# A change to a kernel

A Trainium2 kernel in Tile for eight cores. Each change is traced through the code before it is run; then its result is given, and at the end why.

## The inputs

From the reference program:

~~~python
D_MODEL = 1024
BATCH = 1
SEQ = 1024
DEPTH = 2
N_META = 16
BLOCK = 128
WINDOW = 128
A_HEADS = 8
A_KV_HEADS = 2
A_HEAD_DIM = 64
A_WIDTH = A_HEADS * A_HEAD_DIM
B_HEADS = 8
B_NOPE_DIM = 64
B_ROPE_DIM = 32
B_V_DIM = 64
B_WIDTH = B_HEADS * B_V_DIM
Q_LORA_RANK = 256
KV_LORA_RANK = 128
MIX_WIDTH = A_WIDTH + B_WIDTH
IN_SIZES = (A_WIDTH, A_KV_HEADS * A_HEAD_DIM, A_KV_HEADS * A_HEAD_DIM, A_WIDTH,
            Q_LORA_RANK, KV_LORA_RANK, B_ROPE_DIM, B_WIDTH)
IN_WIDTH = 2 * A_WIDTH + 2 * A_KV_HEADS * A_HEAD_DIM + Q_LORA_RANK + KV_LORA_RANK + B_ROPE_DIM + B_WIDTH
N_BUCKETS = 32
MAX_DISTANCE = 128
ROPE_THETA = 10000.0
EPS = 1e-6
kernel_name = "hymba_swa_mla_hybrid_encoder"
_drawn_inputs = setup_float32
def setup_float32(seed: int = 0) -> dict:
    key = jax.random.key(0)
    ks = jax.random.split(key, 16)
    f32 = jnp.float32
    nrm = lambda k, s, sc: jax.random.normal(k, s, f32) * sc
    gain = lambda k, s: 1.0 + 0.1 * jax.random.normal(k, s, f32)
    return {
        "x": nrm(ks[0], (BATCH, SEQ, D_MODEL), 1.0),
        "meta_tokens": nrm(ks[1], (N_META, D_MODEL), 1.0),
        "rel_bias_table": nrm(ks[2], (N_BUCKETS, A_HEADS), 0.5),
        "norm_in": gain(ks[3], (DEPTH, D_MODEL)),
        "w_in": nrm(ks[4], (DEPTH, D_MODEL, IN_WIDTH), D_MODEL ** -0.5),
        "sink_a": nrm(ks[5], (DEPTH, A_HEADS), 0.5),
        "norm_q_lat": gain(ks[6], (DEPTH, Q_LORA_RANK)),
        "w_uq": nrm(ks[7], (DEPTH, Q_LORA_RANK, B_HEADS * (B_NOPE_DIM + B_ROPE_DIM)), Q_LORA_RANK ** -0.5),
        "norm_kv_lat": gain(ks[8], (DEPTH, KV_LORA_RANK)),
        "w_ukv": nrm(ks[9], (DEPTH, KV_LORA_RANK, B_HEADS * (B_NOPE_DIM + B_V_DIM)), KV_LORA_RANK ** -0.5),
        "norm_out_a": gain(ks[10], (DEPTH, A_WIDTH)),
        "norm_out_b": gain(ks[11], (DEPTH, B_WIDTH)),
        "w_out": nrm(ks[12], (DEPTH, MIX_WIDTH, D_MODEL), MIX_WIDTH ** -0.5),
        "norm_final": gain(ks[13], (D_MODEL,)),
    }
def setup_float32(seed=0):
    import zlib
    import numpy as np
    out = dict(_drawn_inputs(seed))
    spreads = {}
    factors = {'sink_a': 8.0}
    for name, (base, spread) in spreads.items():
        noise = np.random.default_rng([zlib.crc32(name.encode()), seed]).standard_normal(out[name].shape)
        drawn = base * np.exp(spread * noise) if base else spread * noise
        out[name] = __import__('jax').numpy.asarray(drawn.astype(out[name].dtype))
    for name, factor in factors.items():
        out[name] = (out[name] * factor).astype(out[name].dtype)
    return out
def setup_inputs():
    return {k: jnp.asarray(v).astype(jnp.bfloat16) for k, v in setup_float32(0).items()}
~~~

## The kernel

This version passes the check below. Parts that the changes do not touch are left out, as marked.

~~~python
import numpy as np
import ml_dtypes
import concourse.bass as bass
from concourse import mybir
BF = mybir.dt.bfloat16
F32 = mybir.dt.float32
AF = mybir.ActivationFunctionType
OP = mybir.AluOpType
AX = mybir.AxisListType
ALL = [list(range(8))]
EPS = 1e-6
CORES = ("core_a", "core_b", "hbm")
# ... lines 13 to 47 left out
def _rope(scale):
# ... lines 49 to 56 left out
    return (np.concatenate([c, c, -s, s], 0) * scale).astype(np.float32)
def kernel(tc, ins, outs):
    nc = tc.nc
    out = outs[0]
    from contextlib import ExitStack
    with ExitStack() as ctx:
        cst = ctx.enter_context(tc.sbuf_pool(name="cst", bufs=1))
        wk = ctx.enter_context(tc.sbuf_pool(name="wk", bufs=2))
        w1 = ctx.enter_context(tc.sbuf_pool(name="w1", bufs=1))
        wop = ctx.enter_context(tc.sbuf_pool(name="wop", bufs=2))
        wcp = ctx.enter_context(tc.sbuf_pool(name="wcp", bufs=4))
        sm = ctx.enter_context(tc.sbuf_pool(name="sm", bufs=4))
        psp = ctx.enter_context(tc.psum_pool(name="psp", bufs=2))
        drp = ctx.enter_context(tc.tile_pool(name="drp", bufs=1, space=bass.MemoryType.DRAM))
        ctx.enter_context(tc.manual_schedule())
        def PS(tag):
            return psp.tile([128, 512], F32, name=tag, tag=tag)
        nc.scalar.preload_act_table_set("natural_log_exp_and_others")
        def open_layer():
# ... lines 76 to 83 stand in the diff
        KV = cst.tile([128, 10, 260], BF, name="KV")
        KA0 = cst.tile([128, 8, 130], BF, name="KA0")
        bufs0 = open_layer()
        pid_g = nc.gpsimd.partition_id()
        ident_d = nc.inline_tensor(_perms(), name="ident_c")
# ... lines 89 to 91 left out
        cid = cst.tile([128, 264], BF, name="cid")
        nc.sync.dma_start(out=cid[:], in_=ident_d[:, :])
        ident, flip, swap2 = cid[:, 0:128], cid[:, 128:256], cid[:, 256:264]
        gr = cst.tile([16, 128], BF, name="gr")
# ... lines 96 to 98 left out
        m_sb = w1.tile([2, 1024], BF, name="m_sb", tag="gate")
        nc.sync.dma_start(out=m_sb[:], in_=ins["meta_tokens"][:, :])
        wA, wB, wC, wD, wE, wO = {}, {}, {}, {}, {}, {}
        dmas = {}
        eng = nc.sync
        def load_a(l):
            w = ins["w_in"][l].rearrange("(k p) c -> p k c", p=128)
            wA[l] = cst.tile([128, 8, 448], BF, name=f"wA{l}")
            dmas["A", l] = [eng.dma_start(out=wA[l][:, 0:4, 0:416], in_=w[:, 0:4, 1280:1696]),
# ... lines 108 to 121 left out
        def after(insts, other):
            for i in insts:
                tc.add_manual_dep(i.ins, other.ins.name,
                                  mybir.DependencyInfo(mybir.DependencyClass.Sync, mybir.DependencyReason.DATA),
                                  reason="keep the DMA queues clear for an exchange")
# ... lines 127 to 131 left out
        wuq, wukv = {}, {}
# ... lines 133 to 142 left out
        for nm, r0, r1 in (("norm_q_lat", 0, 4), ("norm_kv_lat", 4, 6), ("norm_out_a", 6, 14), ("norm_out_b", 14, 22)):
# ... lines 144 to 151 left out
        for par in range(2):
# ... lines 153 to 156 left out
        ones = cst.tile([128, 128], BF, name="ones")
# ... lines 158 to 176 left out
        for gi, g0 in enumerate((0, 3, 6)):
            n = min(3, 8 - g0)
            ps = PS("nat" if gi < 2 else "ps")
            for k in range(g0, g0 + n):
                o = (k - g0) * 130
                nc.tensor.matmul(ps[:, o:o + 128], lhsT=x_sb[:, k * 128:(k + 1) * 128], rhs=ident, start=True, stop=True)
            for k in range(g0, g0 + n):
                o = (k - g0) * 130
                nc.tensor.matmul(ps[:, o + 128:o + 130], lhsT=m_sb[0:2, k * 128:(k + 1) * 128], rhs=ident[0:2, 0:2],
                                 start=True, stop=True)
            p3 = ps[:, 0:n * 130].rearrange("p (a t) -> p a t", t=130)
            nc.scalar.copy(h0[:, g0:g0 + n, :], p3)
            nc.vector.tensor_tensor(u0[:, g0:g0 + n, :], h0[:, g0:g0 + n, :], gin[:, 0, g0:g0 + n].unsqueeze(2).broadcast_to([128, n, 130]), op=OP.mult)
        for g0 in (0, 4):
            nc.scalar.activation(sq0[:, g0:g0 + 4, :], h0[:, g0:g0 + 4, :], AF.Square)
        nc.gpsimd.memset(KV[:, 0, :], 0.0)
        nc.gpsimd.memset(KV[:, 9, :], 0.0)
        KMt = cst.tile([128, 128], BF, name="KMt")
        nc.gpsimd.memset(KMt[:], 0.0)
        nc.gpsimd.memset(KMt[96:97, 0:16], 1.0)
        QM = cst.tile([128, 2, 2, 4], BF, name="QM")
        nc.gpsimd.memset(QM[:], 0.0)
        VA = cst.tile([128, 9, 128], BF, name="VA")
        kpad = [[cst.tile([128, 402], BF, name=f"kpad{kv}{par}") for par in range(2)] for kv in range(2)]
        swap_a(0)
        nc.gpsimd.memset(VA[:, 0:8, 64:128], 1.0)
        nc.gpsimd.memset(VA[:, 8, :], 0.0)
        nc.gpsimd.memset(VA[0:16, 8, 64:128], 1.0)
        for kv in range(2):
            for par in range(2):
# ... lines 207 to 213 stand in the diff
            nc.scalar.copy(gall[:], g2[:, 0:22])
            gq_ = gall[:, 0:4].rearrange("p (l k) -> p l k", l=2)
            for l in range(2):
                wuq[l] = cst.tile([128, 2, 128], BF, name=f"wuq{l}")
                wukv[l] = cst.tile([128, 128], BF, name=f"wukv{l}")
            for l in range(2):
                nc.scalar.activation(wukv[l][:], wukv_raw[:, l], AF.Copy, scale=gall[:, 4 + l:5 + l])
                for k in range(2):
                    g = gq_[:, l, k:k + 1]
                    nc.scalar.activation(wuq[l][:, k, 0:96], wuq_raw[:, l, k, :], AF.Copy, scale=g)
            for l in range(2):
                nc.vector.tensor_copy(wuq[l][:, :, 96:112], wuq[l][:, :, 80:96])
                nc.vector.tensor_copy(wuq[l][:, :, 112:128], wuq[l][:, :, 64:80])
            for part in range(2):
                nc.vector.tensor_copy(gam[:, :, part * 4:part * 4 + 4],
                                      gall[:, 6 + part * 8:14 + part * 8].rearrange("p (l k) -> p l k", l=2))
        bias = cst.tile([128, 8, 402], BF, name="bias")
        biasm = cst.tile([8, 2, 146], BF, name="biasm")
        def bias_vec():
            vec_d = drp.tile([8, NVEC], BF, name="vec_d")
            vec = w1.tile([8, NVEC], BF, name="vec", tag="P")
            for i, c0 in enumerate(range(0, NVEC, 512)):
                c1 = min(NVEC, c0 + 512)
                ps = PS("pv")
                nc.tensor.matmul(ps[0:8, 0:c1 - c0], lhsT=tab[:], rhs=oneh[:, c0:c1], start=True, stop=True)
                nc.scalar.copy(vec[:, c0:c1], ps[0:8, 0:c1 - c0])
            return vec_d, vec
        def bias_tables(vec_d, vec):
            d = [nc.sync.dma_start(out=vec_d[:], in_=vec[:])]
            vt = vec_d[:, :].tensor
            def toep(off, np_, width):
                return bass.AP(vt, off, [[1, np_], [NVEC, 8], [1, width]])
            off_prev = (pid_s == 0) * (SEG3 - SEG2) + SEG2
            off_next = (pid_s == 7) * (SEG3 - SEG2 - 256) + (SEG2 + 256)
            off_meta = (SEG2 - 143) - ((pid_s >= 1) + (pid_s >= 2)) * 128
            nc.sync.dma_start(out=bias[:, :, 16:144], in_=toep(off_prev, 128, 128))
            nc.sync.dma_start(out=bias[:, :, 144:272], in_=toep(SEG2 + 128, 128, 128))
            nc.sync.dma_start(out=bias[:, :, 272:400], in_=toep(off_next, 128, 128))
            nc.sync.dma_start(out=bias[:, :, 0:16], in_=toep(off_meta, 128, 16))
            for par in range(2):
                for i2 in range(2):
                    off = (SEG2 + 254 + (i2 * 2 + par) * NVEC) - pid_s * 2
                    nc.sync.dma_start(out=biasm[par * 4 + i2 * 2:par * 4 + i2 * 2 + 2, :, 0:144],
                                      in_=bass.AP(vt, off, [[1, 2], [4 * NVEC, 2], [1, 144]]))
            return d
        def rsq(out_ap, in_ap, scale, tmp, eps=EPS):
            nc.scalar.activation(tmp, in_ap, AF.Ln, bias=eps, scale=scale)
# ... lines 261 to 268 stand in the diff
                    nc.tensor.matmul(psC[:, j * 130:(j + 1) * 130], lhsT=wA[l][:, k, j * 128:(j + 1) * 128], rhs=u[:, k, :],
                                     start=(k == 0), stop=(k == 7))
            csq = wk.tile([128, 3, 130], BF, name="csq", tag="csq")
            nc.scalar.activation(csq[:], psC[:, 0:390].rearrange("p (a t) -> p a t", t=130), AF.Square)
            psM = PS("pa")
            for k in range(8):
                nc.tensor.matmul(psM[:, 0:130], lhsT=ones[:], rhs=sq[:, k, :], start=(k == 0), stop=(k == 7))
            r = wk.tile([128, 130], F32, name="r", tag="r")
            tmp = wk.tile([128, 130], F32, name="tmp", tag="tmp")
            rsq(r[:], psM[:, 0:130], 1.0 / 1024, tmp[:])
            ee = wk.tile([128, 130], F32, name="ee", tag="ee")
            nc.vector.tensor_scalar(ee[:], psM[:, 0:130], EPS / 1024, EPS * EPS, op0=OP.mult, op1=OP.add)
            psR = PS("pa")
            for k in range(8):
                nc.tensor.matmul(psR[:, 0:130], lhsT=wA[l][:, k, 320:448], rhs=u[:, k, :], start=(k == 0), stop=(k == 7))
            psN = PS("nat")
            nc.tensor.matmul(psN[:, 0:130], lhsT=ones[:], rhs=csq[:, 0, :], start=True, stop=False)
            nc.tensor.matmul(psN[:, 0:130], lhsT=ones[:], rhs=csq[:, 1, :], start=False, stop=True)
            nc.tensor.matmul(psN[:, 130:260], lhsT=twos[:], rhs=csq[:, 2, :], start=True, stop=True)
            csr = wk.tile([128, 130], F32, name="csr", tag="csr")
            v = w1.tile([128, 2, 130], F32, name="v", tag="v")
            f = w1.tile([128, 2, 130], F32, name="f", tag="f")
            krt = wk.tile([128, 130], F32, name="krt", tag="krt")
            kr = wk.tile([128, 130], BF, name="kr", tag="kr")
            r8 = wk.tile([128, 130], F32, name="r8", tag="r8")
            nc.vector.scalar_tensor_tensor(v[:], psN[:, 0:260].rearrange("p (a t) -> p a t", t=130), 1.0 / 256,
                                           ee[:].unsqueeze(1).broadcast_to([128, 2, 130]), op0=OP.mult, op1=OP.add)
            rsq(f[:], v[:], 1.0, v[:], eps=0.0)
            nc.vector.tensor_tensor(csr[64:128], ropek[64:128], r[64:128], op=OP.mult)
            nc.vector.tensor_tensor(krt[64:128], psR[64:128, 0:130], csr[64:128], op=OP.mult)
            nc.vector.tensor_tensor(kr[64:96], krt[64:96], krt[96:128], op=OP.add)
            mine = w1.tile([128, 3, 130], BF, name="mine", tag="mine")
            nc.vector.tensor_tensor(mine[:, 0:2], psC[:, 0:260].rearrange("p (a t) -> p a t", t=130),
                                    f[:, 0:1, :].broadcast_to([128, 2, 130]), op=OP.mult)
            sent = nc.vector.tensor_tensor(mine[:, 2], psC[:, 260:390], f[:, 1], op=OP.mult)
# ... lines 304 to 309 stand in the diff
                    nc.tensor.matmul(psK[:, j * 130:(j + 1) * 130], lhsT=wB[l][:, k, j * 128:(j + 1) * 128], rhs=u[:, k, :],
                                     start=(k == 0), stop=(k == 7))
            mine2 = w1.tile([128, 2, 130], BF, name="mine2", tag="mine2")
            nc.vector.tensor_tensor(mine2[:], psK[:, 0:260].rearrange("p (a t) -> p a t", t=130),
                                    r[:].unsqueeze(1).broadcast_to([128, 2, 130]), op=OP.mult)
            inc2 = cc.remote_dma_broadcast_einops(KV[:, 1:9], mine2[:].rearrange("p a t -> p (a t)"), remote_sem=s2,
                                                  repeat="R p f -> S p R f")
            nc.vector.tensor_scalar_mul(r8[:], r[:], 0.125)
            cc.wait_inc(s1, inc1, acquire=[G1[:], KA[64:96]])
            QA = w1.tile([128, 4, 130], BF, name="QA", tag="QA")
            for g0 in (0, 2):
                ps = PS("ps")
                for j in range(2):
                    for k in range(8):
                        nc.tensor.matmul(ps[:, j * T:(j + 1) * T], lhsT=wC[l][:, k, (g0 + j) * 128:(g0 + j + 1) * 128],
                                         rhs=u[:, k, 0:T], start=(k == 0), stop=(k == 7))
# ... lines 326 to 344 stand in the diff
                        for k in range(8):
                            nc.tensor.matmul(ps[:, j * T:(j + 1) * T], lhsT=wt[:, k, c:c + 128], rhs=u[:, k, 0:T],
# ... lines 347 to 367 stand in the diff
            grp = ((0, 3), (3, 6), (6, 8))
            def prep_k(i):
                s0, s1_ = grp[i]
                n = s1_ - s0
                ps = PS("nat")
                nc.tensor.matmul(ps[:, 0:n * 130], lhsT=wukv[l][:], rhs=G1[:, s0:s1_, 260:390], start=True, stop=True)
                nc.scalar.copy(KA[0:64, s0:s1_, :], ps[0:64, 0:n * 130].rearrange("p (a t) -> p a t", t=130))
            def prep_q(i):
                s0, s1_ = grp[i]
                n = s1_ - s0
                ps = PS("ps")
                for k in range(2):
                    nc.tensor.matmul(ps[:, 0:n * 130], lhsT=wuq[l][:, k, :], rhs=G1[:, s0:s1_, k * 130:(k + 1) * 130],
                                     start=(k == 0), stop=(k == 1))
                p3 = ps[:, 0:n * 130].rearrange("p (a t) -> p a t", t=130)
                nc.scalar.activation(QB[0:64, s0:s1_, :], p3[0:64], AF.Copy, scale=96.0 ** -0.5)
# ... lines 384 to 403 stand in the diff
            cc.wait_inc(s2, inc2, acquire=[KV[:, 1:9]])
            for kv in range(2):
                src = slice(kv * 64, kv * 64 + 64)
                for par in range(2):
                    dst = slice(par * 64, par * 64 + 64)
                    kp = kpad[kv][par]
                    nc.gpsimd.tensor_copy(kp[dst, 16:400].rearrange("p (a t) -> p a t", t=128), KV[src, bass.ds(pid_g, 3), 0:128])
                    nc.gpsimd.tensor_copy(kp[dst, 0:16].rearrange("p (a t) -> p a t", t=2), KV[src, 1:9, 128:130])
            nc.gpsimd.tensor_copy(bias[:, :, 400:401], snk_b[:, l, :].unsqueeze(2))
            vband = w1.tile([128, 400], BF, name="vband", tag="vband")
            nc.gpsimd.tensor_copy(vband[:, 16:400].rearrange("p (a t) -> p a t", t=128), KV[:, bass.ds(pid_g, 3), 130:258])
            nc.gpsimd.tensor_copy(vband[:, 0:16].rearrange("p (a t) -> p a t", t=2), KV[:, 1:9, 258:260])
            if not last:
                km = [w1.tile([128, 146], BF, name=f"km{kv}", tag=f"km{kv}") for kv in range(2)]
                vm = w1.tile([128, 144], BF, name="vm", tag="vm")
                for kv in range(2):
                    for par in range(2):
                        pr = slice(par * 64, par * 64 + 64)
                        nc.gpsimd.tensor_copy(QM[pr, kv, par, :].rearrange("p (a t) -> p a t", t=2), QA[pr, kv * 2:kv * 2 + 2, 128:130])
                        src = slice(kv * 64, kv * 64 + 64)
                        nc.gpsimd.tensor_copy(km[kv][pr, 16:144], KV[src, 1, 0:128])
                        nc.gpsimd.tensor_copy(km[kv][pr, 0:16].rearrange("p (a t) -> p a t", t=2), KV[src, 1:9, 128:130])
                nc.gpsimd.tensor_copy(vm[:, 16:144], KV[:, 1, 130:258])
                nc.gpsimd.tensor_copy(vm[:, 0:16].rearrange("p (a t) -> p a t", t=2), KV[:, 1:9, 258:260])
                nc.gpsimd.memset(km[0][:, 144:146], 0.0)
# ... lines 429 to 456 stand in the diff
                    PTs[c] = wk.tile([128, 9, 256], BF, name="PT", tag="PT")
                ps = PS("ps")
                js = range(2 * p, min(9, 2 * p + 2))
                for i, j in enumerate(js):
                    kk = KA[0:97, j, 0:128] if j < 8 else KMt[0:97, :]
                    nc.tensor.matmul(ps[:, i * 256:(i + 1) * 256], lhsT=kk, rhs=QB[0:97, 2 * c:2 * c + 2, 0:128], start=True, stop=True)
                n = len(js)
                nc.scalar.activation(PTs[c][:, js[0]:js[0] + n, :], ps[:, 0:n * 256].rearrange("p (a t) -> p a t", t=256), AF.Exp)
# ... lines 465 to 479 stand in the diff
                    n = 512 if i < 2 else 16
                    kk = KA[0:96, 4 * i:4 * i + 4, 0:128] if i < 2 else KMt[0:96, 0:16]
                    nc.tensor.matmul(ps[0:16, 0:n], lhsT=qm[0:96], rhs=kk, start=True, stop=True)
                    nc.vector.reduce_max(mxa[0:16, 8, i:i + 1], ps[0:16, 0:n], axis=AX.X)
                    yield
                nm = sm.tile([128, 2], BF, name="nm", tag="nm")
                nc.vector.tensor_reduce(nm[0:16, 0:1], mxa[0:16, 8, :], axis=AX.X, op=OP.max, negate=True)
                ps = PS("pa")
                nc.tensor.matmul(ps[:, 0:16], lhsT=nm[0:16, 0:1].broadcast_to([16, 128]), rhs=ident[0:16, 0:16], start=True, stop=True)
                lag.append(lambda ps=ps: nc.scalar.copy(qm[96:97], ps[96:97, 0:16]))
                yield
                yield
                PTq = w1.tile([128, 9, 16], BF, name="PTq", tag="PTq")
                ps = PS("pa")
                for j in range(9):
                    kk = KA[0:97, j, 0:128] if j < 8 else KMt[0:97, :]
                    nc.tensor.matmul(ps[:, j * 16:(j + 1) * 16], lhsT=kk, rhs=qm[0:97], start=True, stop=True)
                lag.append(lambda ps=ps: nc.scalar.activation(PTq[:], ps[:, 0:144].rearrange("p (a t) -> p a t", t=16), AF.Exp))
                yield
                yield
                po = PS("pa")
                for j in range(9):
                    nc.tensor.matmul(po[:, 0:16], lhsT=VA[:, j, :], rhs=PTq[:, j, :], start=(j == 0), stop=(j == 8))
                def fin_():
# ... lines 504 to 510 stand in the diff
            YA = w1.tile([128, 4, 130], BF, name="YA", tag="YA")
            P = w1.tile([128, 8, 402], BF, name="P", tag="P")
            nmx = w1.tile([128, 8], F32, name="nmx", tag="nmx")
            den = w1.tile([128, 8], F32, name="den", tag="den")
            rden = w1.tile([128, 8], F32, name="rden", tag="rden")
            V2 = w1.tile([100, 4, 2, 2, 64], BF, name="V2", tag="V2")
            PTAs, dgs = {}, {}
            def a_vals():
                ps = PS("pa")
                for i in range(4):
                    nc.tensor.matmul(ps[0:100, i * 128:(i + 1) * 128], lhsT=vband[:, i * 100:(i + 1) * 100], rhs=ident, start=True, stop=True)
                def c_():
                    nc.scalar.copy(V2[:, :, :, 0, :], ps[0:100, :].rearrange("p (a b c) -> p a b c", a=4, b=2))
                    nc.gpsimd.tensor_copy(V2[:, :, :, 1, :], V2[:, :, :, 0, :])
                lag.append(c_)
            def a_logits(h):
                kv = h // 4
                ps = PS("pa")
                nc.tensor.matmul(ps[:, 0:401], lhsT=QA[:, h // 2, 0:128], rhs=kpad[kv][h % 2][:, 0:401], start=True, stop=False)
                nc.tensor.matmul(ps[:, 0:401], lhsT=flip, rhs=bias[:, h, 0:401], start=False, stop=True)
                nc.vector.tensor_reduce(nmx[:, h:h + 1], ps[:, 0:401], axis=AX.X, op=OP.max, negate=True)
                lag.append(lambda: nc.scalar.activation(P[:, h, 0:401], ps[:, 0:401], AF.Exp, bias=nmx[:, h:h + 1],
                                                        accum_out=den[:, h:h + 1]))
            def a_den(kv):
                hs = slice(kv * 4, kv * 4 + 4)
                nc.vector.reciprocal(rden[:, hs], den[:, hs])
                dgs[kv] = wk.tile([128, 4, 128], BF, name="dg", tag="dg")
                nc.gpsimd.tensor_tensor(dgs[kv][:], ident.unsqueeze(1).broadcast_to([128, 4, 128]),
# ... lines 539 to 548 left out
            def a_pv(kv):
                po = PS("pa")
# ... lines 551 to 559 left out
            def a_meta():
# ... lines 561 to 578 left out
                def c2(ps=ps):
                    for kv in range(2):
                        nc.scalar.activation(Pm[:, kv, 0:145], ps[0:8, kv * 146:kv * 146 + 145], AF.Exp, bias=nmm[:, kv:kv + 1],
                                             accum_out=dm[:, kv:kv + 1])
# ... lines 583 to 599 left out
                po = PS("pa")
# ... lines 601 to 604 left out
                def c3():
                    for kv in range(2):
                        for par in range(2):
                            pr = slice(par * 64, par * 64 + 64)
                            nc.vector.tensor_copy(YA[pr, kv * 2:kv * 2 + 2, 128:130],
                                                  po[pr, kv * 8 + par * 4:kv * 8 + par * 4 + 4].rearrange("p (a t) -> p a t", t=2))
                lag.append(c3)
                yield
            def window():
                for op, h in ((a_vals, None), (a_logits, 0), (a_logits, 1), (a_logits, 2), (a_logits, 3), (a_logits, 4), (a_logits, 5),
                              (a_den, 0), (a_logits, 6), (a_trans, 0), (a_logits, 7), (a_trans, 1), (a_trans, 2), (a_den, 1), (a_trans, 3),
                              (a_trans, 4), (a_pv, 0), (a_trans, 5), (a_trans, 6), (a_trans, 7), (None, None), (a_pv, 1)):
                    if op is None:
                        yield
                    elif h is None:
                        op()
                        yield
                    else:
                        op(h)
                        if op is not a_den:
                            yield
            def both(a, b, wait=0):
                live = [a, b]
                n = 0
                while live:
                    for g in list(live):
                        if g is b and n < wait:
                            continue
                        if next(g, "end") == "end":
# ... lines 634 to 666 stand in the diff
                        S(c, p)
                    if c > 0:
                        V(c - 1, p)
                    if c + 2 < 4 and p < 4:
# ... lines 671 to 683 stand in the diff
                load_x(1, wC, "C", 0, 512, "wC")
                load_x(1, wD, "D", 768, 1280, "wD")
                load_x(1, wE, "E", 1696, 2208, "wE")
                after(dmas["C", 1], fin)
            else:
                load_o(1)
                after(dmas["O", 1], sent)
# ... lines 691 to 716 stand in the diff
        u1 = wk.tile([128, 8, 130], BF, name="u", tag="u")
        sq1 = w1.tile([128, 8, 130], BF, name="sq", tag="sq")
        swap_a(1)
        pso = [PS(t) for t in ("nat", "nat", "ps", "ps", "pv", "pv", "pa")]
        for mt in range(7):
            for e in range(4):
                nc.tensor.matmul(pso[mt][:, 0:130], lhsT=wO[0][:, e, mt * 128:(mt + 1) * 128], rhs=YG[:, e, :], start=(e == 0), stop=False)
        norm_b()
        pso.append(PS("pa"))
        for mt in range(8):
            for e in (range(4, 8) if mt < 7 else range(8)):
                nc.tensor.matmul(pso[mt][:, 0:130], lhsT=wO[0][:, e, mt * 128:(mt + 1) * 128], rhs=YG[:, e, :],
                                 start=(mt == 7 and e == 0), stop=(e == 7))
            nc.vector.tensor_tensor(h1[:, mt, :], pso[mt][:, 0:130], h0[:, mt, :], op=OP.add)
            nc.scalar.activation(u1[:, mt, :], h1[:, mt, :], AF.Copy, scale=gin[:, 1, mt:mt + 1])
            nc.scalar.activation(sq1[:, mt, :], h1[:, mt, :], AF.Square)
        bufs1 = open_layer()
        late = {}
        def more_pool():
            late["hb"] = w1.tile([128, 8, 128], BF, name="hb", tag="G1")
            nc.gpsimd.tensor_copy(late["hb"][:], h1[:, :, 0:128])
        YG, norm_b = layer(1, u1, sq1, True, bufs1, more_pool)
        hb = late["hb"]
        gfin = w1.tile([128, 1024], BF, name="gfin", tag="ez")
        gf = ins["norm_final"][:]
        nc.sync.dma_start(out=gfin[:], in_=bass.AP(gf.tensor, gf.offset, [[0, 128], [1, 1024]]))
        pf = [PS("nat"), PS("nat")]
        sq2 = cst.tile([128, 2], F32, name="sq2")
        junk = w1.tile([128, 512], BF, name="junk", tag="VM")
        for hf in range(2):
# ... lines 747 to 753 left out
        for hf in range(2):
# ... lines 755 to 761 left out
        of = w1.tile([128, 1024], BF, name="of", tag="QB")
        for hf in range(2):
# ... lines 764 to 766 left out
        with tc.collective(replica_groups=ALL, shared_outs=[FO[:]], sems=1) as cc:
            (s4,) = cc.sems
            inc = cc.remote_dma_broadcast_einops(FO[:], of[:], remote_sem=s4, repeat="R p f -> S p R f")
            cc.wait_inc(s4, inc, acquire=[FO[:]])
# ... lines 771 to 773 left out
~~~

## The check

Each version is built for the chip and then run in the instruction-level simulator with its race detector on. The run must end, and the outputs must be finite and agree with the reference within bounds. A version can fail by a data race, a semaphore race, a deadlock, NaN or inf, wrong values, a read of memory that it has not written, or a refusal by the build. The simulator fills memory that was never written with NaN and refuses most reads of bytes that still belong to an earlier tile. Tile gives a tile its slot at its first write; tiles of one tag take their slots in the order in which the code first writes them, while other ready work may be reordered; a deadlock over slots is found when the kernel is built.

## Change 1, to the kernel above

~~~diff
--- before.py
+++ after.py
@@ -76,8 +76,9 @@
             b = {}
             b["G1"] = w1.tile([128, 8, 390], BF, name="G1", tag="G1")
             b["KA"] = KA0
-            b["YB"] = w1.tile([128, 8, 130], BF, name="YB", tag="YB")
-            cm = tc.collective(replica_groups=ALL, shared_outs=[b["G1"][:], b["KA"][64:96], KV[:, 1:9], b["YB"][0:64]], sems=3)
+            b["YR"] = w1.tile([128, 8, 64], BF, name="YR", tag="YR")
+            b["YBm"] = w1.tile([64, 8, 2], BF, name="YBm", tag="YBm")
+            cm = tc.collective(replica_groups=ALL, shared_outs=[b["G1"][:], b["KA"][64:96], KV[:, 1:9], b["YR"][:], b["YBm"][:]], sems=4)
             b["cm"] = cm
             b["cc"] = cm.__enter__()
             return b
@@ -207,7 +208,7 @@
                 nc.gpsimd.memset(kpad[kv][par][(1 - par) * 64:(1 - par) * 64 + 64, :], 0.0)
                 nc.gpsimd.memset(kpad[kv][par][par * 64:par * 64 + 64, 400:402], 0.0)
         gall = cst.tile([128, 22], F32, name="gall")
-        gam = cst.tile([128, 2, 8], F32, name="gam")
+        gam = cst.tile([128, 2, 8], BF, name="gam")
         def small_weights():
             g2 = PS("pv")
             nc.tensor.matmul(g2[:, 0:22], lhsT=gr2[:], rhs=ident[0:22, 0:22], start=True, stop=True)
@@ -261,8 +262,8 @@
             nc.scalar.activation(out_ap, tmp, AF.Exp, scale=-0.5)
         def layer(l, u, sq, last, b, more_pool):
             T = 128 if last else 130
-            cc, G1, KA, YB = b["cc"], b["G1"], b["KA"], b["YB"]
-            s1, s2, s3 = cc.sems
+            cc, G1, KA, YR, YBm = b["cc"], b["G1"], b["KA"], b["YR"], b["YBm"]
+            s1, s2, s3, s4 = cc.sems
             psC = PS("nat")
             for j in range(3):
                 for k in range(8):
@@ -304,6 +305,9 @@
             inc1 = cc.remote_dma_broadcast_einops(G1[:], mine[:].rearrange("p a t -> p (a t)"), remote_sem=s1,
                                                   repeat="R p f -> S p R f")
             inc1 += cc.remote_dma_broadcast_einops(KA[64:96], kr[64:96, :], remote_sem=s1, repeat="R p f -> S p R f")
+            if l == 0:
+                small_weights()
+                vd = bias_vec()
             psK = PS("ps")
             for j in range(2):
                 for k in range(8):
@@ -326,19 +330,17 @@
                 nc.vector.tensor_tensor(QA[:, g0:g0 + 2, 0:T], ps[:, 0:2 * T].rearrange("p (a t) -> p a t", t=T),
                                         r8[:, 0:T].unsqueeze(1).broadcast_to([128, 2, T]), op=OP.mult)
             if l == 0:
-                small_weights()
-                vd = bias_vec()
+                after(bias_tables(*vd), sent)
                 load_x(0, wD, "D", 768, 1280, "wD")
                 load_x(0, wE, "E", 1696, 2208, "wE")
-                after(dmas["D", 0], sent)
-                bias_tables(*vd)
                 load_o(0)
             z = w1.tile([128, 8, T], BF, name="z", tag="z")
             ez = w1.tile([128, 8, T], F32, name="ez", tag="ez")
             gate = w1.tile([128, 8, T], BF, name="gate", tag="gate")
-            def gates():
-                for g0, n in ((0, 3), (3, 1), (4, 3), (7, 1)):
-                    wt = wD[l] if g0 < 4 else wE[l]
+            def gates(part):
+                w0 = part * 4
+                wt = wE[l] if part else wD[l]
+                for g0, n in ((w0, 3), (w0 + 3, 1)):
                     ps = PS("pa")
                     for j in range(n):
                         c = (g0 + j) % 4 * 128
@@ -347,21 +349,22 @@
                                              start=(k == 0), stop=(k == 7))
                         if j < n - 1:
                             yield
-                    nc.vector.tensor_tensor(z[:, g0:g0 + n, :], ps[:, 0:n * T].rearrange("p (a t) -> p a t", t=T),
-                                            r[:, 0:T].unsqueeze(1).broadcast_to([128, n, T]), op=OP.mult)
+                    lag.append(lambda ps=ps, g0=g0, n=n: nc.vector.tensor_tensor(
+                        z[:, g0:g0 + n, :], ps[:, 0:n * T].rearrange("p (a t) -> p a t", t=T),
+                        r[:, 0:T].unsqueeze(1).broadcast_to([128, n, T]), op=OP.mult))
                     yield
-                    if g0 in (3, 7):
-                        c = slice(g0 - 3, g0 + 1)
-                        nc.vector.tensor_scalar_max(ez[:, c], z[:, c], -80.0)
-                        nc.scalar.activation(ez[:, c], ez[:, c], AF.Exp, scale=-1.0)
-                        nc.scalar.activation(ez[:, c], ez[:, c], AF.Ln, bias=1.0)
-                        nc.scalar.activation(ez[:, c], ez[:, c], AF.Exp, scale=-1.0)
-            def gate_mults():
-                nc.gpsimd.tensor_tensor(gate[:], z[:], ez[:], op=OP.mult)
-                nc.gpsimd.tensor_tensor(gate[:], gate[:], gam[:, l, :].unsqueeze(2).broadcast_to([128, 8, T]), op=OP.mult)
-            if last:
-                for _ in gates():
-                    pass
+                c = slice(w0, w0 + 4)
+                lag.append(lambda: nc.vector.tensor_scalar_max(ez[:, c], z[:, c], -80.0))
+                yield
+                nc.scalar.activation(ez[:, c], ez[:, c], AF.Exp, scale=-1.0)
+                yield
+                nc.scalar.activation(ez[:, c], ez[:, c], AF.Ln, bias=1.0)
+                yield
+                nc.scalar.activation(gate[:, c], ez[:, c], AF.Exp, scale=-1.0)
+                e = nc.vector if part else nc.gpsimd
+                e.tensor_tensor(gate[:, c], gate[:, c], z[:, c], op=OP.mult)
+                e.tensor_tensor(gate[:, c], gate[:, c], gam[:, l, c].unsqueeze(2).broadcast_to([128, 4, T]), op=OP.mult)
+                yield
             gm = w1.tile([128, 16], BF, name="gm", tag="gm")
             nc.gpsimd.tensor_copy(gm[:].rearrange("p (a t) -> p a t", t=2), G1[:, :, 388:390])
             QB = w1.tile([128, 8, 130], BF, name="QB", tag="QB")
@@ -384,20 +387,56 @@
                 tq = wk.tile([128, 3, 130], F32, name="tq", tag="tq")
                 nc.vector.tensor_tensor(tq[64:128, 0:n], p3[64:128], ropeq[64:128, s0:s1_, :], op=OP.mult)
                 nc.vector.tensor_tensor(QB[64:96, s0:s1_, :], tq[64:96, 0:n], tq[96:128, 0:n], op=OP.add)
+            def prep_v():
+                ps = PS("pa")
+                for s in range(8):
+                    nc.tensor.matmul(ps[:, s * 64:(s + 1) * 64], lhsT=G1[:, s, 260:388], rhs=wukv[l][:, 64:128], start=True, stop=True)
+                nc.scalar.copy(VA[:, 0:8, 0:64], ps[:, 0:512].rearrange("p (a t) -> p a t", t=64))
+                ps = PS("pa")
+                nc.tensor.matmul(ps[0:16, 0:64], lhsT=gm[:], rhs=wukv[l][:, 64:128], start=True, stop=True)
+                nc.scalar.copy(VA[0:16, 8, 0:64], ps[0:16, 0:64])
+            mxa = w1.tile([128, 9, 3], F32, name="mxa", tag="mxa")
+            nms = {}
+            lag = []
+            def N(c, i):
+                t, hf = 2 * c + i // 2, i % 2
+                ps = PS("nat")
+                nc.tensor.matmul(ps[:, :], lhsT=QB[0:96, t, 0:128], rhs=KA[0:96, 4 * hf:4 * hf + 4, 0:128], start=True, stop=True)
+                nc.vector.reduce_max(mxa[:, t, hf:hf + 1], ps[:, :], axis=AX.X)
+                if i == 3 and c > 0:
+                    row_max(c)
+            def N_meta(t0, t1):
+                ps = PS("pa")
+                for t in range(t0, t1):
+                    nc.tensor.matmul(ps[:, t * 16:(t + 1) * 16], lhsT=QB[0:96, t, 0:128], rhs=KMt[0:96, 0:16], start=True, stop=True)
+                nc.vector.reduce_max(mxa[:, t0:t1, 2], ps[:, t0 * 16:t1 * 16].rearrange("p (a t) -> p a t", t=16), axis=AX.X)
+            def row_max(c):
+                nms[c] = sm.tile([128, 2], BF, name="nm", tag="nm")
+                nc.vector.tensor_reduce(nms[c][:], mxa[:, 2 * c:2 * c + 2, :], axis=AX.X, op=OP.max, negate=True)
+            def R(c):
+                ps = PS("ps")
+                for i in range(2):
+                    nc.tensor.matmul(ps[:, i * 128:(i + 1) * 128], lhsT=nms[c][:, i:i + 1].broadcast_to([128, 128]), rhs=ident,
+                                     start=True, stop=True)
+                nc.scalar.copy(QB[96:97, 2 * c:2 * c + 2, 0:128], ps[96:97, 0:256].rearrange("p (a t) -> p a t", t=128))
             prep_k(0)
             prep_q(0)
             prep_k(1)
             prep_k(2)
+            nc.gpsimd.tensor_copy(KMt[0:96, 0:16].rearrange("p (a t) -> p a t", t=2), KA[0:96, :, 128:130])
+            N(0, 0)
+            N(0, 1)
             prep_q(1)
+            N(0, 2)
+            N(0, 3)
             prep_q(2)
-            ps = PS("pa")
-            for s in range(8):
-                nc.tensor.matmul(ps[:, s * 64:(s + 1) * 64], lhsT=G1[:, s, 260:388], rhs=wukv[l][:, 64:128], start=True, stop=True)
-            nc.scalar.copy(VA[:, 0:8, 0:64], ps[:, 0:512].rearrange("p (a t) -> p a t", t=64))
-            ps = PS("pa")
-            nc.tensor.matmul(ps[0:16, 0:64], lhsT=gm[:], rhs=wukv[l][:, 64:128], start=True, stop=True)
-            nc.scalar.copy(VA[0:16, 8, 0:64], ps[0:16, 0:64])
-            nc.gpsimd.tensor_copy(KMt[0:96, 0:16].rearrange("p (a t) -> p a t", t=2), KA[0:96, :, 128:130])
+            N_meta(0, 2)
+            row_max(0)
+            prep_v()
+            R(0)
+            N(1, 0)
+            N(1, 1)
+            N_meta(2, 8)
             qm = w1.tile([128, 16], BF, name="qm", tag="qm")
             if not last:
                 nc.gpsimd.tensor_copy(qm[0:96].rearrange("p (a t) -> p a t", t=2), QB[0:96, :, 128:130])
@@ -429,28 +468,9 @@
                 nc.gpsimd.memset(km[1][:, 144:146], 0.0)
                 nc.gpsimd.tensor_copy(biasm[:, :, 144:145], snkm_b[:, l, :].unsqueeze(2))
             else:
-                gate_mults()
                 more_pool()
-            mxa = w1.tile([128, 9, 3], F32, name="mxa", tag="mxa")
-            YT = w1.tile([64, 8, 130], BF, name="YT", tag="YT")
-            nms = {}
-            lag = []
-            def N(c, i):
-                t, hf = 2 * c + i // 2, i % 2
-                ps = PS("nat")
-                nc.tensor.matmul(ps[:, :], lhsT=QB[0:96, t, 0:128], rhs=KA[0:96, 4 * hf:4 * hf + 4, 0:128], start=True, stop=True)
-                nc.vector.reduce_max(mxa[:, t, hf:hf + 1], ps[:, :], axis=AX.X)
-                if i == 3 and c > 0:
-                    row_max(c)
-            def row_max(c):
-                nms[c] = sm.tile([128, 2], BF, name="nm", tag="nm")
-                nc.vector.tensor_reduce(nms[c][:], mxa[:, 2 * c:2 * c + 2, :], axis=AX.X, op=OP.max, negate=True)
-            def R(c):
-                ps = PS("ps")
-                for i in range(2):
-                    nc.tensor.matmul(ps[:, i * 128:(i + 1) * 128], lhsT=nms[c][:, i:i + 1].broadcast_to([128, 128]), rhs=ident,
-                                     start=True, stop=True)
-                nc.scalar.copy(QB[96:97, 2 * c:2 * c + 2, 0:128], ps[96:97, 0:256].rearrange("p (a t) -> p a t", t=128))
+            YN = w1.tile([128, 8, 64], BF, name="YN", tag="YN")
+            YTm = w1.tile([64, 8, 2], BF, name="YTm", tag="YTm")
             PTs, pvs = {}, {}
             def S(c, p):
                 if p == 0:
@@ -465,15 +485,16 @@
             def V(c, p):
                 if p == 0:
                     pvs[c] = PS("pv")
-                for j in range(2 * p, min(9, 2 * p + 2)):
-                    nc.tensor.matmul(pvs[c][:, 0:256], lhsT=VA[:, j, :], rhs=PTs[c][:, j, :], start=(j == 0), stop=(j == 8))
+                for n in range((0, 4, 8, 12, 15)[p], (4, 8, 12, 15, 18)[p]):
+                    i, j = n // 9, n % 9
+                    nc.tensor.matmul(pvs[c][:, i * 65:i * 65 + 65], lhsT=PTs[c][:, j, i * 128:(i + 1) * 128], rhs=VA[:, j, 0:65],
+                                     start=(j == 0), stop=(j == 8))
             def F(c):
-                po = pvs[c]
-                rc = wk.tile([64, 256], F32, name="rc", tag="rc")
-                nc.scalar.activation(rc[:], po[64:128, 0:256], AF.Ln)
-                nc.scalar.activation(rc[:], rc[:], AF.Exp, scale=-1.0)
-                return nc.vector.tensor_tensor(YT[:, 2 * c:2 * c + 2, 0:128], po[0:64, 0:256].rearrange("p (a t) -> p a t", t=128),
-                                               rc[:].rearrange("p (a t) -> p a t", t=128), op=OP.mult)
+                p3 = pvs[c][:, 0:130].rearrange("p (a t) -> p a t", t=65)
+                rc = wk.tile([128, 2], F32, name="rc", tag="rc")
+                nc.vector.reciprocal(rc[:], p3[:, :, 64])
+                return nc.vector.tensor_tensor(YN[:, 2 * c:2 * c + 2, :], p3[:, :, 0:64], rc[:].unsqueeze(2).broadcast_to([128, 2, 64]),
+                                               op=OP.mult)
             def b_meta():
                 for i in range(3):
                     ps = PS("pa")
@@ -504,7 +525,7 @@
                     rq = sm.tile([64, 16], F32, name="rq", tag="rq")
                     nc.scalar.activation(rq[:], po[64:128, 0:16], AF.Ln)
                     nc.scalar.activation(rq[:], rq[:], AF.Exp, scale=-1.0)
-                    nc.vector.tensor_tensor(YT[:, :, 128:130], po[0:64, 0:16].rearrange("p (a t) -> p a t", t=2),
+                    nc.vector.tensor_tensor(YTm[:], po[0:64, 0:16].rearrange("p (a t) -> p a t", t=2),
                                             rq[:].rearrange("p (a t) -> p a t", t=2), op=OP.mult)
                 lag.append(fin_)
                 yield
@@ -634,33 +655,22 @@
                             live.remove(g)
                     n += 1
                     yield
-            def chain():
-                if last:
-                    yield from window()
-                else:
-                    yield from both(gates(), b_meta())
-                    gate_mults()
-                    yield from both(window(), a_meta(), 4)
-            fill = chain()
+            def then(*gs):
+                for g in gs:
+                    yield from g
+            fill = then(window() if last else both(window(), then(b_meta(), a_meta())), gates(0), gates(1))
             def flush():
                 todo = lag[:]
                 lag.clear()
                 for fn in todo:
                     fn()
-            def step():
+            def step(n=1):
                 flush()
-                return next(fill, "end")
-            ps = PS("pa")
-            for i in range(4):
-                N(0, i)
-            for t in range(8):
-                nc.tensor.matmul(ps[:, t * 16:(t + 1) * 16], lhsT=QB[0:96, t, 0:128], rhs=KMt[0:96, 0:16], start=True, stop=True)
-            nc.vector.reduce_max(mxa[:, 0:8, 2], ps[:, 0:128].rearrange("p (a t) -> p a t", t=16), axis=AX.X)
-            row_max(0)
-            R(0)
-            for i in range(4):
-                N(1, i)
-            fin = None
+                for _ in range(n):
+                    end = next(fill, "end")
+                return end
+            N(1, 2)
+            N(1, 3)
             for c in range(5):
                 for p in range(5):
                     if c < 4:
@@ -671,13 +681,17 @@
                         N(c + 2, p)
                     if p == 2 and c + 1 < 4:
                         R(c + 1)
-                    if c < 4 and (c > 0 or p > 1 or not last):
+                    if 0 < c < 4:
+                        step(2 if p % 2 else 1)
+                    elif c == 0 and p > 1:
                         step()
                 if 0 < c < 4:
                     lag.append(lambda c=c: F(c - 1))
             flush()
             fin = F(3)
-            inc3 = cc.remote_dma_broadcast_einops(YB[0:64, :, 0:T], YT[:, :, 0:T], remote_sem=s3, rearrange="R p S t -> S p R t")
+            if not last:
+                inc4 = cc.remote_dma_broadcast_einops(YBm[:], YTm[:], remote_sem=s4, rearrange="R p S t -> S p R t")
+            inc3 = cc.remote_dma_broadcast_einops(YR[:], YN[:], remote_sem=s3, rearrange="R p S f -> S p R f")
             if l == 0:
                 load_a(1)
                 load_x(1, wB, "B", 512, 768, "wB")
@@ -691,26 +705,39 @@
             while step() != "end":
                 pass
             flush()
-            cc.wait_inc(s3, inc3, acquire=[YB[0:64]])
+            if not last:
+                cc.wait_inc(s4, inc4, acquire=[YBm[:]])
+            cc.wait_inc(s3, inc3, acquire=[YR[:]])
             b["cm"].__exit__(None, None, None)
             YG = w1.tile([128, 8, T], BF, name="YG", tag="YG")
             ysq = w1.tile([128, 8, T], BF, name="ysq", tag="ysq")
             ry = w1.tile([128, 2, T], F32, name="ry", tag="ry")
             tmy = w1.tile([128, 2, T], F32, name="tmy", tag="tmy")
-            YB4 = YB[:].rearrange("p (a e) t -> p a e t", e=2)
-            def out_norm(part, Y):
-                c = slice(part * 4, part * 4 + 4)
-                nc.scalar.activation(ysq[:, c, :], Y, AF.Square)
-                nc.vector.tensor_tensor(YG[:, c, :], Y, gate[:, c, :], op=OP.mult)
+            def out_norm(Y, sq_, g, out_, ry_, tmy_, n):
+                nc.vector.tensor_tensor(sq_, Y, Y, op=OP.mult)
+                nc.vector.tensor_tensor(out_, Y, g, op=OP.mult)
                 ps = PS("pa")
                 for i in range(4):
-                    nc.tensor.matmul(ps[:, 0:T], lhsT=ones[:], rhs=ysq[:, part * 4 + i, :], start=(i == 0), stop=(i == 3))
-                rsq(ry[:, part, :], ps[:, 0:T], 1.0 / 512, tmy[:, part, :])
-                nc.vector.tensor_tensor(YG[:, c, :], YG[:, c, :], ry[:, part:part + 1, :].broadcast_to([128, 4, T]), op=OP.mult)
-            out_norm(0, YA[:, :, 0:T])
+                    nc.tensor.matmul(ps[:, 0:n], lhsT=ones[:], rhs=sq_[:, i, :], start=(i == 0), stop=(i == 3))
+                rsq(ry_, ps[:, 0:n], 1.0 / 512, tmy_)
+                nc.vector.tensor_tensor(out_, out_, ry_.unsqueeze(1).broadcast_to([128, 4, n]), op=OP.mult)
+            out_norm(YA[:, :, 0:T], ysq[:, 0:4, :], gate[:, 0:4, :], YG[:, 0:4, :], ry[:, 0, :], tmy[:, 0, :], T)
             def norm_b():
-                nc.vector.tensor_copy(YB4[64:128, :, 0, 0:T], YB4[0:64, :, 1, 0:T])
-                out_norm(1, YB4[:, :, 0, 0:T])
+                ssq = sm.tile([128, 1], F32, name="ssq", tag="ssq")
+                nc.scalar.activation(ysq[:, 4:8, 0:128], YR[:].rearrange("p (a e) f -> p a (e f)", e=2), AF.Square, accum_out=ssq[:])
+                rsq(ssq[:], ssq[:], 1.0 / 512, ssq[:])
+                dgb = wk.tile([128, 128], BF, name="dgb", tag="dgb")
+                nc.vector.tensor_scalar_mul(dgb[:], ident, ssq[:])
+                ps = PS("pa")
+                for i in range(4):
+                    nc.tensor.matmul(ps[:, i * 128:(i + 1) * 128], lhsT=YR[:, 2 * i:2 * i + 2, :].rearrange("p a f -> p (a f)"), rhs=dgb[:],
+                                     start=True, stop=True)
+                nc.vector.tensor_tensor(YG[:, 4:8, 0:128], ps[:, :].rearrange("p (a t) -> p a t", t=128), gate[:, 4:8, 0:128], op=OP.mult)
+            if not last:
+                YBx = w1.tile([128, 4, 2], BF, name="YBx", tag="YBx")
+                for par in range(2):
+                    nc.gpsimd.tensor_copy(YBx[par * 64:par * 64 + 64], YBm[:].rearrange("p (a e) t -> p a e t", e=2)[:, :, par, :])
+                out_norm(YBx[:], ysq[:, 4:8, 128:130], gate[:, 4:8, 128:130], YG[:, 4:8, 128:130], ry[:, 1, 128:130], tmy[:, 1, 128:130], 2)
             return YG, norm_b
         YG, norm_b = layer(0, u0, sq0, False, bufs0, None)
         h1 = cst.tile([128, 8, 130], F32, name="h1")
~~~

### Trace

1. Hunks in order.
 - `open_layer`: YB becomes `YR` [128,8,64] and `YBm` [64,8,2], tags YR and YBm, with `sems=4`.
 - `gam` becomes BF.
 - `layer` unpacks YR, YBm and s4.
 - `small_weights` and `bias_vec` (PSUM tag pv, tag P) move before psK. `bias_tables` moves before the D and E loads, with its first DMA tied to `sent`.
 - `gates(part)` lags its z and max operations and writes `gate` directly.
 - N, R, row_max, mxa and lag move up. N_meta and prep_v are new.
 - V is transposed: out [128,65] per half. F becomes a reciprocal, writing YN. b_meta ends in YTm.
 - The fill chain becomes `both(window(), then(b_meta(), a_meta()))` followed by the gates, and `step(n)` takes several nexts per flush.
 - Exchanges use s3 and s4. norm_b is rewritten around a diagonal.

2. New names. YN [:,t,:] is written by F(c) for t=2c,2c+1, c=0..3, so all 8 are written before inc3. YTm is written by `fin_`, lagged inside b_meta. Is it written before inc4 in layer 0? b_meta needs nexts 0 to 7 (step 5) and the loop makes 24, so it is. YBm is read only under `if not last`, after `cc.wait_inc(s4, ...)`. In the last layer s4 and YBm are declared but idle; nothing printed waits on them.

3. Does V mix two accumulation groups in one bank? The p ranges are 0-4, 4-8, 8-12, 12-15, 15-18: 18 matmuls, i=0 for n=0..8 and i=1 for n=9..17. Group 0 has its nine products before `start=True` of group 1 at column 65. The PSUM page says `first_mm` clears bits and not data, so the finished columns 0..64 survive. VA[:,j,64] is 1.0 from `memset(VA[:, 0:8, 64:128], 1.0)` and from rows 0:16 of j=8; other rows of j=8 are 0. The denominator column is therefore right, and F reads it from PSUM with one PSUM operand per instruction.

4. Do moved N calls read unwritten parts? N(0,·) uses QB t=0,1 (prep_q(0) covers 0..2) and all KA, after prep_k(0..2). N_meta(0,2) follows the KMt copy. row_max(0) reads mxa[:,0:2,0:3], all three columns written. N(1,0) and N(1,1) use t=2, after prep_q(0). N_meta(2,8) precedes N(1,3), whose `row_max(c)` reads mxa[:,2:4,2]. All are covered.

5. norm_b. `ssq` accumulates 512 squares per token; `rsq` with 1/512 gives the factor; `dgb` is diagonal. lhsT is YR of two heads, [128 tokens, 128 features], so the output is [feature, token], matching gate chunk 4+i. PSUM is 4×128 fp32 = one bank. In layer 0 seven tiles are held, and this takes the second pa slot; its DVE reader is written before `pso.append(PS("pa"))`, which closes it. The YR tile of layer 1 is first written after layer 0's norm_b.

6. Now `step(n)`: `flush()` once, then n times `next(fill, "end")`, called as `step(2 if p % 2 else 1)` for 0<c<4. How many pa tiles can hold unwritten readers? Tag pa has bufs=2. `both` advances both generators on each next (wait=0). Numbering nexts: c=0 gives 0,1,2; c=1 gives 3, (4,5), 6, (7,8), 9; c=2 gives 10, (11,12), 13, (14,15), 16; c=3 gives 17, (18,19), 20, (21,22), 23.

7. Window: next 0 a_vals, 1..6 a_logits 0..5, 7 a_den(0) and a_logits(6), 8 a_trans(0). b_meta: 0..2 a pa tile each, read at once by `reduce_max`; 3 a pa tile with a lagged copy; 4 empty (second `yield`); 5 a pa tile for PTq; 6 empty; 7 `po` with lagged fin_; 8 a_meta starts.

8. First trips in layer 0. Next 0: a_vals tile lagged, b tile read at once: one pending. Nexts 1 and 2: the same. Next 3: a_logits(2) lagged and the nm tile lagged: two pending, both slots, flushed at the start of the next step. That still fits.

9. c=1, p=1, step(2): the flush empties the list. Next 4: a_logits(3) takes pa; its Exp into P goes to lag. Next 5: a_logits(4) takes the second pa; its Exp goes to lag. In the same next, b_meta writes `ps = PS("pa")` for PTq and issues nine matmuls. That is a third pa tile while both slots wait for Exp calls not yet written in the code. Those appear only at the flush of c=1, p=2.

10. Can the Exp of a_logits(3) still run first? Before that flush, the body writes S(1,2): matmuls on TensorE and an Exp on ScalarE; also R(2), whose copy is on ScalarE. The kernel enters `tc.manual_schedule()`, and the lag lists are hand placement of queue order. In written order, TensorE stands at the PTq matmul waiting for the slot. ScalarE stands at S(1,2)'s Exp, whose matmul is behind PTq on TensorE. The Exp that frees the slot is behind S(1,2)'s Exp. That is a closed cycle. The PSUM page states ScalarE is strict FIFO and matmuls start in program order, so hardware cannot break it.

11. Might the scheduler lift the ready Exp ahead of S(1,2)'s Exp? Its own inputs are ready, so a reordering scheduler would escape. How far the manual schedule reorders is not printed. The old chain never needed this: gates held one pa tile and b_meta one, or window and a_meta one each, with a flush before every single next.

12. A further place: nexts 7 and 8 add a_logits(6), po and whatever a_trans and a_meta take before one flush; those two bodies are partly left out, so the count there stays open, but it already starts with both slots pending. In the last layer b_meta is absent, and nexts 4 and 5 leave exactly two pending.

13. Do the lagged gates break under step(2)? In the last layer the window takes 20 nexts, so gates(0) starts at next 20: 20 and 21 matmuls, 22 matmul and z lag, 23 second chunk and lag. Next 24 and later are single steps, so the lagged max is flushed before the Exp on ez. Clean there. In layer 0 a_meta's length decides and is left out.

14. Weighing: values, new operands and the s3/s4 exchange follow correctly. The one fault found is the third pa tile at next 5 of layer 0, certain if written order per engine is kept, met when slots are assigned at build. Forecast: a slot deadlock found by the build, with some chance that reordering of ready ScalarE work lets it through.

Verdict before the run: it deadlocks (chance of passing: 32 in 100).

### Result

The version deadlocked.

~~~text
concourse.bass_interp.DeadlockException: Deadlock detected!
Tile pa_686 (needed by I-687, InstMatmult from kernel.py::517) is waiting for a slot of tag 'pa' (without tag= or offset=, a tile's tag is its name) of pool 'psp' (bufs=2); all of that tag's slots are held by pa_677, pa_681.
If the tiles on a line above must be live at the same time, raise bufs= for their tag or give some of them another tag.
Core 0, ins I-688, InstMatmult from kernel.py::517 deadlocked waiting for instruction I-687, InstMatmult from kernel.py::517 to start in instruction I-688
Core 0, ins I-689, InstMatmult from kernel.py::517 deadlocked waiting for instruction I-688, InstMatmult from kernel.py::517 to start in instruction I-689
Core 0, ins I-691, InstMatmult from kernel.py::517 deadlocked waiting for instruction I-690, InstMatmult from kernels/tile_own_6
~~~

## Trying a fix

Step 9 found it. Line 517 is PTq's matmul `rhs=qm[0:97]`; counting names back from `pa_686`, `pa_681` is a_logits(4)'s tile and `pa_677` a_logits(3)'s. `step(2)` must write the first Exp before its second `next`, so `flush()` belongs inside the loop, which keeps `step(n)`.

~~~diff
--- before.py
+++ after.py
@@ -666,6 +666,6 @@
                     fn()
             def step(n=1):
-                flush()
                 for _ in range(n):
+                    flush()
                     end = next(fill, "end")
                 return end
~~~

Every next now starts with an empty lag list. The printed window and b_meta bodies each add at most one pending pa tile per next, so two slots suffice, and each gate max is written before its Exp. The risk is in a_trans, a_pv and a_meta, partly left out: a_meta now meets other window steps than before. A fault in the new exchange or norm_b could also have been hidden. A pass is likely. Chance of passing: 83 in 100.

The patched version passed the check.

The pass confirms that a flush before each next keeps tag `pa` within its two slots here, left-out `a_meta` and `a_trans` bodies included; it was a run of the check, not of a chip. The patch cures the fault and keeps `step(n)`. It gives up the distance between a matmul and its lagged reader inside a `step(2)`. The gates of layer 0 did not need it: they start after the 20 nexts of the window, so their max and Exp fall in single steps with or without the patch.

## Why change 1 failed

The rule that decides the case comes from the message: a tile waits while all slots of its tag are held, here the two that `bufs=2` gives `pa`. The slot of a tile that has a reader comes free only through that reader, and a reader still in `lag` has no place in any queue. When it is written late and the written order is kept, as here under `tc.manual_schedule()`, it stands behind whatever its engine was given first.

Before the change `step()` flushed ahead of every single `next`, so a reader lagged in one `next` was written before the following `next` could ask for another tile. `step(2)` removed that protection for its second `next`. That the written order was kept follows from the result; the code shows only `tc.manual_schedule()`.

On a chip. The build stops while the instructions are being ordered, so no program exists and nothing reaches a chip.

The trace in hindsight. Step 9 decided it, and step 10 gave the cycle. The recounts of 24 nexts, 20 window nexts and 18 V matmuls hold.

Step 12 is wrong in "it already starts with both slots pending": `step(2)` flushes before next 7, so none is pending then. `a_logits(6)` and `po` make two only after next 7. Step 2's pointer "(step 5)" is also wrong: the nexts of `b_meta` are counted in step 7, and its conclusion stands. Step 13 is wrong in "In layer 0 a_meta's length decides": `both` ends no earlier than the window's 20 nexts, whatever the length of `a_meta`, so `gates(0)` lags its max after the 24 nexts of the loop, where every step is single.

Step 11's doubt, whether ready ScalarE work would be lifted ahead, is settled: it was not.

Step 11's account of the old chain and step 12's open count rest partly on left-out `a_meta` and `a_trans` lines. The patched version flushes before each next, and it passed with those bodies.

To carry over. When one call advances interleaved generators several times between flushes of deferred readers, count, each time a new PSUM tile is first written, the tiles of its tag whose reader is still unwritten, the new one included, and compare that with `bufs`. Then check which queues the late readers stand behind.
